# A change to a kernel

A Trainium2 kernel in Tile. Each change is traced through the code before it is run; then its result is given, and at the end why.

## The reference

~~~python
import math
import jax, jax.numpy as jnp
from jax import lax
import numpy as np
D_MODEL = 1024
BATCH = 1
SEQ = 256
DEPTH = 2
N_A = DEPTH // 2
N_B = DEPTH - N_A
N_DENSE = (DEPTH + 1) // 2
N_MOE = DEPTH // 2
CONV_WIDTH = 3
HEAD_DIM = 64
N_HEADS = D_MODEL // (2 * HEAD_DIM)
V_DIM = 2 * HEAD_DIM
D_FF = 256 * ((8 * D_MODEL // 3 + 255) // 256)
N_EXPERTS = 8
TOP_K = 2
D_FF_EXPERT = 7 * D_MODEL // 2
Q_BLOCK = 128
EPS = 1e-6
kernel_name = "yoco_shortconv_diffattn_moe"
def rmsnorm(x, g):
    xf = x.astype(jnp.float32)
    y = xf * lax.rsqrt(jnp.mean(xf * xf, axis=-1, keepdims=True) + EPS)
    return (y * g.astype(jnp.float32)).astype(x.dtype)
def lambda_init(layer_idx_1based):
    return 0.8 - 0.6 * math.exp(-0.3 * (layer_idx_1based - 1))
def swiglu(h, w_gu, w_down):
    gu = h @ w_gu
    g, u = jnp.split(gu, 2, axis=-1)
    return (jax.nn.silu(g) * u) @ w_down
def short_conv_mixer(h, w_in, conv_w, w_out):
    S = h.shape[1]
    bcv = h @ w_in
    b, c, v = jnp.split(bcv, 3, axis=-1)
    u = c * v
    up = jnp.pad(u, ((0, 0), (CONV_WIDTH - 1, 0), (0, 0)))
    z = up[:, 0:S] * conv_w[0]
    for j in range(1, CONV_WIDTH):
        z = z + up[:, j:j + S] * conv_w[j]
    return (b * z) @ w_out
def shared_kv(stream, ln_kv, w_kv, k_norm):
    Bsz, S, _ = stream.shape
    h = rmsnorm(stream, ln_kv)
    kv = h @ w_kv
    k = kv[..., :2 * N_HEADS * HEAD_DIM].reshape(Bsz, S, N_HEADS, 2, HEAD_DIM)
    k = rmsnorm(k, k_norm)
    v = kv[..., 2 * N_HEADS * HEAD_DIM:].reshape(Bsz, S, N_HEADS, V_DIM)
    return k, v
def diff_attention(h, k, v, w_q, q_norm, lam_params, sub_norm, w_o, lam_init):
    Bsz, S, _ = h.shape
    scale = HEAD_DIM ** -0.5
    q = (h @ w_q).reshape(Bsz, S, N_HEADS, 2, HEAD_DIM)
    q = rmsnorm(q, q_norm) * scale
    lp = lam_params.astype(jnp.float32)
    lam = (jnp.exp(jnp.sum(lp[0] * lp[1])) - jnp.exp(jnp.sum(lp[2] * lp[3])) + lam_init)
    n_blk = S // Q_BLOCK
    qb = q.reshape(Bsz, n_blk, Q_BLOCK, N_HEADS, 2, HEAD_DIM).transpose(1, 0, 2, 3, 4, 5)
    kpos = jnp.arange(S)
    def block(args):
        qi, bi = args
        s = jnp.einsum('bqhcd,bkhcd->bhcqk', qi, k).astype(jnp.float32)
        qpos = bi * Q_BLOCK + jnp.arange(Q_BLOCK)
        mask = kpos[None, :] <= qpos[:, None]
        s = jnp.where(mask, s, -jnp.inf)
        p = jax.nn.softmax(s, axis=-1)
        a = p[:, :, 0] - lam * p[:, :, 1]
        return jnp.einsum('bhqk,bkhe->bqhe', a.astype(v.dtype), v)
    o = lax.map(block, (qb, jnp.arange(n_blk)))
    o = o.transpose(1, 0, 2, 3, 4).reshape(Bsz, S, N_HEADS, V_DIM)
    o = rmsnorm(o, sub_norm) * (1.0 - lam_init)
    return o.reshape(Bsz, S, N_HEADS * V_DIM) @ w_o
def moe_swiglu(h, w_router, w_gu_e, w_down_e):
    logits = (h @ w_router).astype(jnp.float32)
    top_v, top_i = lax.top_k(logits, TOP_K)
    gates = jax.nn.softmax(top_v, axis=-1)
    combine = jnp.sum(jax.nn.one_hot(top_i, N_EXPERTS, dtype=jnp.float32) * gates[..., None], axis=-2)
    combine = combine.astype(h.dtype)
    out = jnp.zeros_like(h)
    for e in range(N_EXPERTS):
        out = out + combine[..., e:e + 1] * swiglu(h, w_gu_e[e], w_down_e[e])
    return out
def setup_inputs(seed: int = 0) -> dict:
    key = jax.random.key(seed)
    ks = jax.random.split(key, 24)
    D = D_MODEL
    f32 = jnp.float32
    def nrm(k, shape, scale):
        return jax.random.normal(k, shape, f32) * scale
    def gain(k, shape):
        return 1.0 + 0.02 * jax.random.normal(k, shape, f32)
    kv_width = 2 * N_HEADS * HEAD_DIM + N_HEADS * V_DIM
    return {
        "x": jax.random.normal(ks[0], (BATCH, SEQ, D), f32),
        "ln_mix": gain(ks[1], (DEPTH, D)),
        "ln_ffn": gain(ks[2], (DEPTH, D)),
        "conv_w_in": nrm(ks[3], (N_A, D, 3 * D), D ** -0.5),
        "conv_w": nrm(ks[4], (N_A, CONV_WIDTH, D), CONV_WIDTH ** -0.5),
        "conv_w_out": nrm(ks[5], (N_A, D, D), D ** -0.5),
        "ln_kv": gain(ks[6], (D,)),
        "w_kv": nrm(ks[7], (D, kv_width), D ** -0.5),
        "k_norm": gain(ks[8], (HEAD_DIM,)),
        "attn_w_q": nrm(ks[9], (N_B, D, 2 * N_HEADS * HEAD_DIM), D ** -0.5),
        "q_norm": gain(ks[10], (N_B, HEAD_DIM)),
        "lam_params": nrm(ks[11], (N_B, 4, HEAD_DIM), 0.1),
        "sub_norm": gain(ks[12], (N_B, V_DIM)),
        "attn_w_o": nrm(ks[13], (N_B, N_HEADS * V_DIM, D), (N_HEADS * V_DIM) ** -0.5),
        "ffn_w_gu": nrm(ks[14], (N_DENSE, D, 2 * D_FF), D ** -0.5),
        "ffn_w_down": nrm(ks[15], (N_DENSE, D_FF, D), D_FF ** -0.5),
        "router_w": nrm(ks[16], (N_MOE, D, N_EXPERTS), D ** -0.5),
        "moe_w_gu": nrm(ks[17], (N_MOE, N_EXPERTS, D, 2 * D_FF_EXPERT), D ** -0.5),
        "moe_w_down": nrm(ks[18], (N_MOE, N_EXPERTS, D_FF_EXPERT, D), D_FF_EXPERT ** -0.5),
    }
def reference(x, ln_mix, ln_ffn, conv_w_in, conv_w, conv_w_out, ln_kv, w_kv, k_norm,
              attn_w_q, q_norm, lam_params, sub_norm, attn_w_o, ffn_w_gu, ffn_w_down,
              router_w, moe_w_gu, moe_w_down):
    k_sh = None
    v_sh = None
    for i in range(DEPTH):
        h = rmsnorm(x, ln_mix[i])
        if i < N_A:
            x = x + short_conv_mixer(h, conv_w_in[i], conv_w[i], conv_w_out[i])
        else:
            j = i - N_A
            x = x + diff_attention(h, k_sh, v_sh, attn_w_q[j], q_norm[j], lam_params[j],
                                   sub_norm[j], attn_w_o[j], lambda_init(i + 1))
        h = rmsnorm(x, ln_ffn[i])
        if i % 2 == 0:
            x = x + swiglu(h, ffn_w_gu[i // 2], ffn_w_down[i // 2])
        else:
            x = x + moe_swiglu(h, router_w[i // 2], moe_w_gu[i // 2], moe_w_down[i // 2])
        if i == N_A - 1:
            k_sh, v_sh = shared_kv(x, ln_kv, w_kv, k_norm)
    return x
_drawn_inputs = setup_inputs
def setup_inputs(seed=0):
    import zlib
    import numpy as np
    out = dict(_drawn_inputs(seed))
    spreads = {}
    factors = {'ln_kv': 2.851, 'k_norm': 4.676, 'q_norm': 2.86, 'sub_norm': 3.72}
    for name, (base, spread) in spreads.items():
        noise = np.random.default_rng([zlib.crc32(name.encode()), seed]).standard_normal(out[name].shape)
        drawn = base * np.exp(spread * noise) if base else spread * noise
        out[name] = __import__('jax').numpy.asarray(drawn.astype(out[name].dtype))
    for name, factor in factors.items():
        out[name] = (out[name] * factor).astype(out[name].dtype)
    return out
~~~

## The kernel

This version passes the check below. Parts that the changes do not touch are left out, as marked.

~~~python
import math
from contextlib import ExitStack
from functools import partial
import concourse.bass as bass
import concourse.tile as tile
from concourse import mybir
from concourse._compat import with_exitstack
from concourse.masks import make_identity
F32 = mybir.dt.float32
F32R = mybir.dt.float32r
I32 = mybir.dt.int32
AF = mybir.ActivationFunctionType
ALU = mybir.AluOpType
AX = mybir.AxisListType
PSUM = bass.MemoryType.PSUM
P = 128
EPS = 1e-6
# ... lines 18 to 24 stand in the diff
SLOTS = GROUP * GROUPS
TURNS = [0, 5, 1, 2, 6, 3, 4, 7]
# ... lines 27 to 38 stand in the diff
    128.08, 128.09, 128.14, 128.15, 128.22, 128.24, 128.26, 128.28, 128.23, 128.25, 128.27, 128.29, 121.01, 128.16,
    128.21, 128.07, 128.2]
@with_exitstack
def trunk(ctx: ExitStack, tc: tile.TileContext, x, ln_mix, ln_ffn, conv_w_in, conv_w, conv_w_out,
          ln_kv, w_kv, k_norm, attn_w_q, q_norm, lam_params, sub_norm, attn_w_o, ffn_w_gu,
          ffn_w_down, router_w, moe_w_gu, moe_w_down, out):
    nc = tc.nc
    D = x.shape[2]
    KD = D // P
    NT = x.shape[1] // P
    NE = moe_w_gu.shape[1]
    FE = moe_w_down.shape[2]
    F = ffn_w_down.shape[1]
    PE, ACT, DVE = mybir.EngineType.PE, mybir.EngineType.Activation, mybir.EngineType.DVE
    LAM_INIT = 0.8 - 0.6 * math.exp(-0.3)
    assert NT == 2 and KD == 8
    const = ctx.enter_context(tc.tile_pool(name="const", bufs=1))
    small = ctx.enter_context(tc.tile_pool(name="small", bufs=4))
    psum = ctx.enter_context(tc.tile_pool(name="psum", bufs=4, space=PSUM))
    split = ctx.enter_context(tc.tile_pool(name="split", bufs=SPLIT))
    rawp = ctx.enter_context(tc.tile_pool(name="raw", bufs=RAW))
    hTp = ctx.enter_context(tc.tile_pool(name="hT", bufs=3))
    pairs = ctx.enter_context(tc.tile_pool(name="pairs", bufs=PAIRS))
    rooms = ctx.enter_context(tc.tile_pool(name="rooms", bufs=ROOMS))
    n_ = [0]
    def nm(s):
        n_[0] += 1
        return f"{s}_{n_[0]}"
    def room(*dims, dt=F32, pool=rooms):
        t = pool.tile([P, 2048], F32, tag="raw", name=nm("room"))
        t = t.bitcast(dt) if dt is not F32 else t
        names = "abc"[:len(dims)]
        spec = f"p ({' '.join(names)}) -> p {' '.join(names)}"
        return t[:, :math.prod(dims)].rearrange(spec, **dict(zip(names, dims)))
    def bank(tag="B"):
        return psum.tile([P, 512], F32, tag=tag, name=nm("ps" + tag))
    def bank3(tag="B"):
        return bank(tag).rearrange("p (a b) -> p a b", b=P)
    def col_src(w, c0, n):
        return w.rearrange("(k p) n -> p k n", p=P)[:, :, c0:c0 + n]
    def row_src(w, r0, n):
        return w[r0:r0 + n].rearrange("(k p) n -> p k n", p=P)
    def load(src, pieces=1, pool=None):
        if not isinstance(src, tuple):
            m = src.shape[1] // 2
            src = (src[:, :m], src[:, m:])
        got = []
        for part in src:
            a, b = part.shape[1:]
            v = room(a, b, pool=pool() if pool else rawp)
            s = a // pieces
            for i in range(pieces):
                nc.sync.dma_start(v[:, i * s:(i + 1) * s], part[:, i * s:(i + 1) * s])
            got += [v[:, i] for i in range(a)]
        return got
# ... lines 94 to 100 left out
    def quarter(v, g, place):
# ... lines 102 to 105 left out
        def to_hi(j=None):
            if j is None and g is None:
                nc.scalar.activation(hi[:, :n * b], whole, AF.Copy)
            else:
                for j in range(n) if j is None else [j]:
                    nc.scalar.activation(got[j][0], v[j], AF.Copy, scale=1.0 if g is None else g[:, j:j + 1])
# ... lines 112 to 122 left out
    def quarters(v, g=None):
        places.append(places.pop(0))
        per = max(1, 1024 // v[0].shape[1])
        return [quarter(v[i:i + per], None if g is None else g[:, i:i + per], place)
                for i, place in zip(range(0, len(v), per), places[0])]
    def halves(v, g=None, fine=False, pool=()):
        got = []
        for q, hi, lo in quarters(v, g):
# ... lines 131 to 139 left out
    def run_at(at, i):
        for p, f in at:
            if p == i:
                f()
    def cols(ps, xT, w, outer="k", at=()):
# ... lines 145 to 148 left out
        for i, (t, k) in enumerate(order):
            run_at(at, i)
            xh, xl = xT(t)
            mm3(ps[t][:, :w0], xh[:, k], xl[:, k], *w[k], k == 0, k == n - 1)
    def rows(acc, aT, w, first, last, outer="all", f0=0, at=(), cuts=CUTS):
        n = len(w)
        ts_, hs_ = range(len(acc)), range(len(cuts))
# ... lines 156 to 161 left out
        for i, (t, h, k) in enumerate(seq):
            run_at(at, i)
# ... lines 164 to 166 left out
            mm3(acc[t][h][:, :m], aT[t][0][:, f0 + k], aT[t][1][:, f0 + k], wh, wl,
                first and k == 0, last and k == n - 1)
    xs = [const.tile([P, D], F32, tag=f"x{t}", name=f"x{t}") for t in range(NT)]
    def load_x(t):
        nc.sync.dma_start(xs[t], x[0, t * P:(t + 1) * P, :])
    def rows_of(src):
        return src.rearrange("j (k p) -> (j k) p", p=P)
# ... lines 174 to 177 left out
    w_in0 = load(col_src(conv_w_in[0], 0, 512), 2)
    load_x(1)
    w_in1 = load(col_src(conv_w_in[0], D, 512))
# ... lines 181 to 184 left out
    for i, src in ((0, k_norm), (1, q_norm[0])):
        nc.sync.dma_start(vec_rows[6 * KD + i:6 * KD + i + 1].rearrange("o (c d) -> o c d", c=2),
                          bass.AP(tensor=src.tensor, offset=src.offset, ap=[[0, 1], [0, 2], [1, 64]]))
# ... lines 188 to 194 left out
    def turned(rows_, name):
        n = rows_.shape[0]
        got = const.tile([P, n], F32, tag=name, name=name)
        pw = bank()
# ... lines 199 to 201 left out
    pw = bank()
    for _ in range(WARM):
        nc.tensor.transpose(pw[:, :P], ident, ident)
    neg_lam = const.tile([P, 1], F32, tag="nlam", name="neg_lam")
    def late_consts():
        nc.vector.tensor_scalar(g_q, g_q, 64 ** -0.5, None, op0=ALU.mult)
# ... lines 208 to 217 left out
    def rstd_of(ss, n, scale, pre=None):
        r = small.tile([P, 16], F32, tag="rstd", name=nm("rstd"), bufs=6)[:, :n]
        if pre is not None:
            for _ in range(2):
                nc.gpsimd.tensor_tensor(ss, ss, pre, op=ALU.mult)
        nc.gpsimd.tensor_scalar(r, ss, scale, EPS, op0=ALU.mult, op1=ALU.add)
# ... lines 224 to 230 left out
    def evac_by(hi, lo, ps, g):
        nc.scalar.activation(hi, ps, AF.Copy, scale=g)
        nc.vector.scalar_tensor_tensor(lo, ps, g, hi.bitcast(F32), op0=ALU.mult, op1=ALU.subtract)
    def rms(xt):
        ss = small.tile([P, 1], F32, tag="ss", name=nm("ss"))
        nc.scalar.activation(misc[:, 1], xt, AF.Square, accum_out=ss)
        return rstd_of(ss, 1, 1.0 / D)
    def new_T():
        t = room(2, KD, P, dt=F32R, pool=hTp)
        return t[:, 0], t[:, 1]
    def untransposed(t):
        return t.rearrange("p k n -> p (k n)")
    def residual(acc, t, h):
        s = slice(h * 512, h * 512 + 512)
        nc.vector.tensor_add(xs[t][:, s], acc[t][h], xs[t][:, s])
    def accs(n=NT):
        return [[bank("A") for _ in range(2)] for _ in range(n)]
    class Norm:
        def __init__(self):
            self.hT, self.r = {}, {}
        def half(self, t, b, acc=None):
            if acc:
                residual(acc, t, b)
            if b == 0:
                self.hT[t] = new_T()
# ... lines 256 to 262 left out
        def turn(self, t, b, acc=None):
            def run():
                with tc.high_priority():
                    self.half(t, b, acc)
            return run
        def rms(self, t):
            def run():
                self.r[t] = rms(xs[t])
            return run
    w = conv_w_in[0]
    N = Norm()
    mix = turned(mix_rows, "mix")
    N.half(0, 0)
    N.half(0, 1)
    g_mix0, g_mix1 = mix[:, :KD], mix[:, KD:]
# ... lines 278 to 280 left out
    z_ = [room(2, KD, P, dt=F32R) for _ in range(NT)]
    zT = [(z[:, 0], z[:, 1]) for z in z_]
    bc_, uz_ = room(2, NT, 512), room(2, NT, 512)
    def in_tile(c0, at=(), v=None):
        ps = [bank("A") for _ in range(NT)]
        cols(ps, N.of, halves(load(col_src(w, c0, 512)) if v is None else v, g_mix0), "t", at)
        return ps
    def to_T(src, dst):
        pt = bank3()
        for k in range(4):
            nc.tensor.transpose(pt[:, k], src[:, k * P:(k + 1) * P], ident)
# ... lines 292 to 294 left out
    def conv(h, t, u):
        def run():
            to_T(u[t], uT[:, 4 * h:4 * h + 4, t * P:(t + 1) * P])
            z = uz_[:, 1, t].rearrange("p (j n) -> p j n", n=P)
            for j in range(4):
                k = 4 * h + j
                nc.scalar.activation(z[:, j], uT[:, k, t * P:(t + 1) * P], AF.Copy, scale=cw[2][:, k:k + 1])
# ... lines 302 to 308 left out
    def scaled(ps, i):
        got = [bc_[:, i, t] for t in range(NT)]
        for t in range(NT):
            nc.scalar.activation(got[t], ps[t], AF.Copy, scale=N.r[t])
        return got
    at = [(CONV[0], N.turn(1, 0)), (CONV[1], N.turn(1, 1)), (CONV[2], N.rms(0)), (CONV[3], N.rms(1))]
    for h in range(2):
        b = scaled(in_tile(h * 512, at, None if h else w_in0), 0)
        c = scaled(in_tile(D + h * 512, [(5, to_bT(h, 0, b)), (11, to_bT(h, 1, b))],
                           None if h else w_in1), 1)
        if h == 0:
            vec = turned(vec_rows, "vec")
            g_ffn0, g_ffn1, *cw, g_kv = (vec[:, i * KD:(i + 1) * KD] for i in range(6))
            g_k, g_q, g_o = (vec[:, 6 * KD + i:6 * KD + i + 1] for i in range(3))
        pv = in_tile(2 * D + h * 512)
        u = []
        for t in range(NT):
            ut = uz_[:, 0, t]
            nc.vector.scalar_tensor_tensor(ut, pv[t], N.r[t], c[t], op0=ALU.mult, op1=ALU.mult)
            u.append(ut)
        at = [(3, conv(h, 0, u)), (6, conv(h, 1, u))]
    late_consts()
    acc = accs()
    rows(acc, zT, halves(load(row_src(conv_w_out[0], 0, 512))), True, False, "hh", 0,
         at=[(2, conv(1, 0, u)), (4, conv(1, 1, u))])
    N = Norm()
    rows(acc, zT, halves(load(row_src(conv_w_out[0], 512, 512))), False, True, "hh", 4,
         at=[(10, N.turn(0, 0, acc)), (12, N.turn(0, 1, acc))])
# ... lines 337 to 346 left out
    aT_ = [room(2, 2, 512, dt=F32R) for _ in range(2)]
# ... lines 348 to 350 left out
    for gi, (f, n) in enumerate(groups):
        pg = [bank() for _ in range(NT)]
        v = halves(load(col_src(ffn_w_gu[0], f, n)), g_ffn0)
        if gi == 0:
            cols(pg, N.of, v, "t", [(1, N.turn(1, 0, acc)), (3, N.turn(1, 1, acc)), (8, N.rms(0)),
                                    (12, N.rms(1))])
            acc = accs()
        else:
            cols(pg, N.of, v)
        act = []
        for t in range(NT):
            a = act_[:, 2 * (gi % 2) + t]
            nc.scalar.activation(a[:, :n], pg[t][:, :n], AF.Silu, scale=N.r[t])
            act.append(a)
        pu = [bank() for _ in range(NT)]
        cols(pu, N.of, halves(load(col_src(ffn_w_gu[0], F + f, n)), g_ffn0))
        for t in range(NT):
            nc.vector.scalar_tensor_tensor(act[t][:, :n], pu[t][:, :n], N.r[t], act[t][:, :n],
# ... lines 369 to 373 left out
        if pend:
            rows(acc, pend[0], halves(load(row_src(ffn_w_down[0], pend[1], pend[2]))), gi == 1, False,
                 at=[(4, turn_act)])
# ... lines 377 to 380 left out
    rows(acc, pend[0], halves(load(row_src(ffn_w_down[0], pend[1], pend[2]))), False, True, "hh",
         at=[(10, N2.turn(0, 0, acc)), (12, N2.turn(0, 1, acc))])
    N = N2
# ... lines 384 to 386 left out
    heads = [room(2, 4, NT * P, dt=F32R) for _ in range(3)]
    weights = [None, room(4, 2, NT * P)]
    probs = [None, room(2, 8, P, dt=F32R)]
    values = [room(4, 512, dt=F32R, pool=pairs) for _ in range(2)]
# ... lines 391 to 397 left out
    class Normed:
# ... lines 399 to 406 left out
        def scale(self):
            g, w = self.groups, self.width
            self.kn = local.tile([P, 512], F32, tag="act", name=nm("kn"), bufs=3)
            nc.vector.tensor_tensor(self.kn.rearrange("p (g w) -> p g w", w=w),
                                    self.ps.rearrange("p (g w) -> p g w", w=w),
                                    self.r[:, :, None].to_broadcast([P, g, w]), op=ALU.mult)
        def turn(self, g, hi, lo):
            pt = bank3()
            for k in range(4):
                nc.tensor.transpose(pt[:, k], self.kn[:, k * P:(k + 1) * P], ident)
            evac_by(hi, lo, pt, g)
    class Heads:
        def __init__(self, ps, g, room):
            self.ps, self.g, self.n = ps, g, {}
            self.h, self.l = room[:, 0], room[:, 1]
        def norm(self, t):
            def run():
                self.n[t] = Normed(self.ps[t], 8, 64, N.r[t].to_broadcast([P, 8]))
            return run
        def scale(self, t):
            return lambda: self.n[t].scale()
        def turn(self, t):
            s = slice(t * P, (t + 1) * P)
            return lambda: self.n[t].turn(self.g, self.h[:, :, s], self.l[:, :, s])
    def value(ps, t, room):
        return lambda: evac_by(room[:, 2 * t], room[:, 2 * t + 1], ps[t], N.r[t])
    class Softmax:
        def __init__(self, q, k, t):
            self.q, self.k, self.t, self.nk = q, k, t, (t + 1) * P
            self.mx = small.tile([P, 8], F32, tag="mx", name=nm("mx"))
            self.sm = {}
        def scores(self, h0, n):
            q, k, nk = self.q, self.k, self.nk
            qs = slice(self.t * P, (self.t + 1) * P)
            def run():
                ps = [bank(), bank()]
                for h in range(h0, h0 + n):
                    for c in range(2):
                        d = slice(c * 64, c * 64 + 64)
                        mm3(ps[c][:, (h - h0) * nk:(h - h0 + 1) * nk], q.h[d, h, qs], q.l[d, h, qs],
                            k.h[d, h, :nk], k.l[d, h, :nk], True, True)
                for h in range(h0, h0 + n):
                    for c in range(2):
                        s = weights[self.t][:, h, c]
                        nc.vector.tensor_tensor_reduce(
                            out=s, in0=ps[c][:, (h - h0) * nk:(h - h0 + 1) * nk], in1=mask[:, 2 * P - nk:],
                            scale=1.0, scalar=-3.0e38, op0=ALU.add, op1=ALU.max,
                            accum_out=self.mx[:, 2 * h + c:2 * h + c + 1])
                        self.sm[h, c] = s
            return run
        def join(self):
            nmx = small.tile([P, 8], F32, tag="nmx", name=nm("nmx"))
            nc.vector.tensor_scalar(nmx, self.mx, -1.0, None, op0=ALU.mult)
            se = small.tile([P, 8], F32, tag="se", name=nm("se"))
            for h in range(4):
                for c in range(2):
# ... lines 463 to 468 stand in the diff
            nc.vector.reciprocal(c, se[:, 1::2])
            nc.vector.scalar_tensor_tensor(c, c, neg_lam, se[:, 0::2], op0=ALU.mult, op1=ALU.mult)
            self.c = c
        def combine(self):
            c = self.c
            p0, p1 = (weights[self.t][:, :, i] for i in range(2))
            for h in range(4):
                nc.scalar.activation(self.sm[h, 1], self.sm[h, 1], AF.Copy, scale=c[:, h:h + 1])
            nc.gpsimd.tensor_tensor(p0, p0, p1, op=ALU.add)
        def turn(self):
            n = self.t + 1
            self.ph, self.pl = probs[self.t][:, 0], probs[self.t][:, 1]
            for b in range(n):
                pt = bank3()
                for j in range(4):
                    h, kb = divmod(4 * b + j, n)
                    nc.tensor.transpose(pt[:, j], self.sm[h, 0][:, kb * P:(kb + 1) * P], ident)
                evac(self.ph[:, 4 * b:4 * b + 4], self.pl[:, 4 * b:4 * b + 4], pt)
    mixed = {}
    def mix(sm, v, i):
        def run():
            n = sm.t + 1
            po = bank()
            for h in range(4):
                s = slice(h * P, (h + 1) * P)
                for kb in range(n):
                    vh, vl = v[:, 2 * kb], v[:, 2 * kb + 1]
                    mm3(po[:, s], sm.ph[:, h * n + kb], sm.pl[:, h * n + kb], vh[:, s], vl[:, s],
                        kb == 0, kb == n - 1)
            mixed[i, sm.t] = Normed(po, 4, P, sm.r)
        return run
    def out_s(i, t):
# ... lines 501 to 539 stand in the diff
    def new_room():
        if len(ring_) < len(ORDER):
            i = ORDER[len(ring_)]
            ring_.append(last_x if len(ring_) == ORDER.rindex("X") else room(2048, pool={"X": rooms, "Y": pairs, "B": rawp, "S": split, "H": hTp}[i]))
        ring[0] += 1
        return ring_[(ring[0] - 1) % len(ORDER)]
    def by_rows(t):
        return t.rearrange("p (i n) -> p i n", i=2)
    def gate_up_rooms(w, f, n, up):
        src = w.rearrange("(k p) (two n) -> two k p n", p=P, two=2)[up][:, :, f:f + n]
        return [[(slice(0, n), src[k])] for k in range(KD)]
    def down_rooms(w, f, n, apart=False):
        src = w[f:f + n].rearrange("(r p i) n -> r p i n", p=P, i=2)
        if apart:
            return [[(slice(i * D, i * D + D), src[r][:, i]) for i in range(2)] for r in range(n // 256)]
        return [[(None, src[r])] for r in range(n // 256)]
    def load_room(parts):
        r = new_room()
        for c, src in parts:
            nc.sync.dma_start(by_rows(r) if c is None else r[:, c], src)
        return r
    def in_order(experts_, fast=False):
        late_, later_ = [], []
        for j, (gu, down) in enumerate(experts_):
            for f, n in chunks:
                m = len(late_) // 2
                yield from gate_up_rooms(gu, f, n, 0)
                yield from late_[:m]
                yield from gate_up_rooms(gu, f, n, 1)
                yield from late_[m:] or later_
                later_ = []
                late_ = down_rooms(down, f, n, fast and j == NE - 1 and f + n == FE)
                if fast and j + f == 0:
                    yield from late_[:AT_FIRST]
                    later_ = late_[AT_FIRST:]
                    late_ = []
        yield from late_
    numbers = {}
    def weights_of(e):
        if e == 0:
            return moe_w_gu[0, 0], moe_w_down[0, 0]
        return tuple(w[0, bass.ds(numbers[e], 1)].rearrange("o d n -> (o d) n") for w in (moe_w_gu, moe_w_down))
    def all_rooms():
        return in_order((weights_of(e) for e in range(NE)), True)
    srcs = all_rooms()
# ... lines 585 to 590 stand in the diff
    info = [small.tile([P, 2], F32, tag=f"info{t}", name=f"info{t}", bufs=1) for t in range(NT)]
    for t in range(NT):
        nc.gpsimd.iota(info[t][:, :1], pattern=[[1, 1]], base=t * P + 1, channel_multiplier=1,
                       allow_small_or_imprecise_dtypes=True)
    dram = ctx.enter_context(tc.tile_pool(name="dram", bufs=1, space=bass.MemoryType.DRAM))
    before = dram.tile([NT * P, D], F32, name="before")
    ones = local.tile([P, P], F32, tag="ones", name="ones", bufs=1)
    nc.gpsimd.memset(ones, 1.0)
    lower = local.tile([P, NE, NE], F32, tag="lower", name="lower", bufs=1)
    nc.gpsimd.memset(lower, 1.0)
    nc.gpsimd.affine_select(lower, lower, pattern=[[1, NE], [-1, NE]], compare_op=ALU.is_ge, fill=0.0,
                            base=-1, channel_multiplier=0)
    last_x = room(2048)
    hf = [untransposed(i).bitcast(F32) for i in new_T()]
    keep = room(2, 1024).rearrange("p a b -> p (a b)")
    tri = keep[:, 15 * P:]
    nc.gpsimd.affine_select(tri, ones, pattern=[[1, P]], compare_op=ALU.is_ge, fill=0.0, base=-1,
                            channel_multiplier=-1)
    posm = local.tile([P, NT, NE], F32, tag="posm", name="posm", bufs=1)
    gate = local.tile([P, NT, NE], F32, tag="gate", name="gate", bufs=1)
    ranks = {}
    def lights(key, p=slice(0, P)):
        n = p.stop - p.start
        other = key[p, None, :].to_broadcast([n, NE, NE])
        own = key[p, :, None].to_broadcast([n, NE, NE])
        gt = small.tile([P, NE, NE], F32, tag="gt", name=nm("gt"), bufs=2)
        nc.vector.tensor_tensor(gt[p], other, own, op=ALU.is_gt)
        eq = small.tile([P, NE, NE], F32, tag="eq", name=nm("eq"), bufs=2)
        nc.vector.tensor_tensor(eq[p], other, own, op=ALU.is_equal)
        nc.vector.tensor_mul(eq[p], eq[p], lower[p])
        nc.vector.tensor_add(gt[p], gt[p], eq[p])
        ranks[0] = rank = small.tile([P, NE], F32, tag="rank", name=nm("rank"))
# ... lines 623 to 626 left out
    class Route:
# ... lines 628 to 635 left out
        def turn(self, b):
            self.pt = bank3()
            for k in range(4):
                nc.tensor.transpose(self.pt[:, k], xs[self.t][:, (4 * b + k) * P:(4 * b + k + 1) * P], ident)
        def turned(self, b):
            nc.scalar.activation(self.hf[:, 4 * b:4 * b + 4], self.pt, AF.Copy)
        def rms(self):
            for b in range(2):
                nc.scalar.activation(hf[0][:, :512], xs[self.t][:, b * 512:b * 512 + 512], AF.Square,
                                     accum_out=self.ss[:, b:b + 1])
            nc.gpsimd.tensor_tensor(self.ss[:, 0:1], self.ss[:, 0:1], self.ss[:, 1:2], op=ALU.add)
            self.rstd = rstd_of(self.ss[:, 0:1], 1, 1.0 / D)
            nc.gpsimd.tensor_copy(info[self.t][:, 1:], self.rstd)
        def products(self, b):
            if b == 0:
                self.pl = bank()
# ... lines 652 to 668 left out
        def place(self):
            pp = bank()
# ... lines 671 to 707 left out
    class Gather:
# ... lines 709 to 724 left out
        def out(self, b):
            for j in range(self.n):
# ... lines 727 to 729 left out
                else:
                    nc.scalar.activation(dst, self.ps[b][:, j], AF.Copy, scale=g)
        def turn(self, pb, t, groups):
            o = local.tile([P, P], F32, tag="oh", name=nm("oh"))
            nc.vector.tensor_scalar(o, iota[:, :P], self.pos[t], None, op0=ALU.is_equal)
            self.oh[t] = o
            if groups < GROUPS:
                twice_of(o)
                o = twice
            nc.tensor.transpose(pb[:, t * P:(t + 1) * P], o, ident)
# ... lines 740 to 756 left out
    class Fetch:
# ... lines 758 to 786 left out
            nc.gpsimd.indirect_dma_start(out=rows_[:m], out_offset=None, in_=before[:, :],
                                         in_offset=bass.IndirectOffsetOnAxis(ap=number[:m, :1], axis=0))
        def scale(self):
            self.way = local.tile([P, NT * P], F32, tag="back", name=nm("back"))
            nc.vector.tensor_scalar(self.way, iota, self.mine, None, op0=ALU.is_equal)
            m = self.groups * GROUP
            nc.scalar.activation(rows_[:m], rows_[:m], AF.Copy, scale=self.got[:m, 1:2])
        def turn(self, b):
            pt = misc_[b].rearrange("p (k n) -> p k n", n=P)
            for k in range(4):
                nc.tensor.transpose(pt[:, k], rows_[:, (4 * b + k) * P:(4 * b + k + 1) * P], ident)
            for k in range(4):
                dst, g = self.xe[:, 4 * b + k], g_ffn1[:, 4 * b + k:4 * b + k + 1]
                if k % 2:
                    nc.vector.tensor_scalar(dst, pt[:, k, :SLOTS], g, None, op0=ALU.mult)
                else:
                    nc.scalar.activation(dst, pt[:, k, :SLOTS], AF.Copy, scale=g)
        def first_steps(self):
            return [self.one_hot, self.numbers]
        def last_steps(self):
            return [lambda: (self.scale(), self.turn(0)), lambda: self.turn(1)]
    def pos_of(e):
        return [posm[:, t, e:e + 1] for t in range(NT)]
    xe_ = [keep[:, i * KD * SLOTS:(i + 1) * KD * SLOTS].rearrange("p (k s) -> p k s", s=SLOTS) for i in range(2)]
    every = keep[:, 2 * KD * SLOTS:2 * KD * SLOTS + GROUPS * P].rearrange("p (g n) -> p g n", n=P)
    twice = keep[:, 15 * P:]
    acc2 = accs()
    with tc.manual_schedule(engines={PE, ACT, DVE}):
        W0, W1 = way
        g0 = Gather(pos_of(0), [], AT_ONCE)
        for q in w_[0]:
            q[1]()
# ... lines 819 to 826 stand in the diff
            for _ in range(3 if n == 0 else 0):
                nc.tensor.transpose(pw[:, :P], ident, ident)
            for _ in range(n):
                nc.tensor.matmul(pw[:, :256], ident, xs[0][:, :256], start=True, stop=True)
        gu_, misc_ = [], []
        def take_banks():
            gu_.extend(bank("A") for _ in range(GROUPS))
            misc_.append(bank("A"))
            g0.banks += gu_ + misc_
        events += sorted(zip(ROUTE, (
            *(partial(f, b) for w in way for f in (w.residual, w.turn, w.turned, w.products) for b in range(2)),
            *(f for w in way for f in (w.rms, w.choose, w.place, w.placed, w.gates, w.gated)),
            *(partial(g0.one_hot, t) for t in range(NT)),
            *(partial(g0.products, b, t) for t in range(NT) for b in range(0, KD, AT_ONCE)),
            *(partial(g0.out, b) for b in range(0, KD, AT_ONCE)),
            *(partial(warm, n) for n in N_WARM), take_banks, way[-1].fits)),
            key=lambda e: e[0])
        rows(acc2, oT, of_(7), False, True, "kh", 4, at(7))
        fetch(4)
        run_at(at(8), 0)
    misc_.append(bank("B"))
    acc_ = [bank("B") for _ in range(GROUPS)]
    for g, (a, n) in enumerate(((0, P // 2), (0, P // 2), (P // 2, GROUP))):
        nc.gpsimd.tensor_copy(every[:, g].rearrange("p (j s) -> p j s", s=n),
                              ident[:, None, a:a + n].to_broadcast([P, P // n, n]))
    aT_e = [local.tile([P, 512], F32, tag="a" + i, name=nm("a" + i), bufs=1) for i in "hlm"]
    H = P // 2
    y_, rows_ = (untransposed(t).bitcast(F32) for t in new_T())
    nc.gpsimd.memset(y_[SLOTS:], 0.0)
    nc.gpsimd.memset(rows_[SLOTS:], 0.0)
    class Expert:
        def __init__(self, gather, gates, groups):
            self.gather, self.xe, self.gates, self.groups = gather, gather.xe, gates, range(groups)
        def wide(self, n, rooms_of, at=()):
# ... lines 861 to 863 left out
            for k in range(KD):
                r = rooms_of()
                run_at(at, k)
# ... lines 867 to 872 left out
        def gated(self, n):
            h = n // 4
            self.s = []
            for g in self.groups:
                s = local.tile([P, 512], F32, tag="act", name=nm("act"), bufs=3)
                r = self.gather.r
                nc.scalar.activation(s[:, :h], gu_[g][:, :h], AF.Silu, scale=1.0 if r is None else r[:, g:g + 1])
# ... lines 880 to 889 left out
        def turn(self, n):
            h = n // 4
            for g in reversed(self.groups):
                ps = (misc_ + gu_[2:])[g]
                for c in range(h // P):
                    of = slice(c // 2 * 2 * P + c % 2, (c // 2 + 1) * 2 * P, 2) if n == 2048 else slice(c * P, c * P + P)
                    nc.tensor.transpose(ps[:, c * P:(c + 1) * P], self.s[g][:, of], ident)
                if g == 1:
                    nc.vector.tensor_copy(aT_e[g][:, :h], ps[:, :h])
                else:
                    nc.scalar.activation(aT_e[g][:, :h], ps[:, :h], AF.Copy)
# ... lines 901 to 907 left out
        def down_last(self, n, rooms_of):
            m = n // P
            for i in range(m):
                if i % 2 == 0:
                    r = rooms_of()
                for h in range(2):
                    for g in self.groups:
                        j = 2 * h + (i + g) % 2
                        c = i % 2 * D + h * 512
# ... lines 917 to 931 left out
        def down(self, n, part, rooms_of, first=False, last=False):
            for i in part:
                r = rooms_of()
                for g in self.groups:
                    for j in range(4):
                        c = j % 2 * D + j // 2 * 512
                        nc.tensor.matmul(acc_[g][32 * j:32 * j + 32], self.block(n, g, 2 * i + j % 2), r[:, c:c + 512],
                                         start=first and i == 0, stop=last and i == part[-1])
# ... lines 940 to 954 left out
    def store(c=0, n=D):
        for t in range(NT):
            queue = nc.scalar if t and c + n == D else nc.sync
            queue.dma_start(out[0, t * P:(t + 1) * P, c:c + n], xs[t][:, c:c + n])
    def experts(todo, slots, rooms_of, gates, groups_of, late=None):
        seq = [(e, i) for e in todo for i in range(len(chunks))]
        pend, later, ex = None, [], {}
        for e, i in seq:
            n = chunks[i][1]
            at = {0: [], 1: []}
            if i == 0:
                ex[e] = Expert(slots.pop(e), gates(e), groups_of(e))
            else:
                at[0] += later
            if e == 0 and i == 0:
                at[0] += [*(partial(g0.turn, misc_[1], t, groups_of(0)) for t in range(NT)), lambda: g0.back(misc_[1], groups_of(0)),
                          lambda: None, lambda: g0.factors(misc_[0])]
            if 0 <= e < NE - 1:
                if i == 0:
                    nxt = Fetch([by_turn[t][:, 0, e + 1:e + 2] for t in range(NT)], groups_of(e + 1))
                    at[1] += ([lambda: None] * 3 if e == 0 else []) + nxt.first_steps()
                if i == 1:
                    at[1] += nxt.last_steps()
                    slots[e + 1] = nxt
            def behind(half):
                if pend == () and half:
                    x.down(chunks[0][1], range(AT_FIRST, chunks[0][1] // 256), rooms_of)
                if pend:
                    pe, pi = pend
                    m = chunks[pi][1] // 256
                    part = range(half * (m // 2), (half + 1) * (m // 2))
                    ex[pe].down(chunks[pi][1], part, rooms_of, pi == 0, half == 1 and pi == len(chunks) - 1)
            x = ex[e]
            x.wide(n, rooms_of, [(2 + j, f) for j, f in enumerate(at[0])])
# ... lines 989 to 992 left out
            x.wide(n, rooms_of, [(2 + j, f) for j, f in enumerate(at[1])])
            x.act(n)
            behind(1)
            x.turn(n)
# ... lines 997 to 1021 left out
    def late():
# ... lines 1023 to 1027 left out
        key = small.tile([P, NE], F32, tag="key", name="key", bufs=1)
        nc.vector.tensor_copy(key[:, 1:], cnt[:, 1:])
        nc.vector.memset(key[:, :1], 2.0 * NT * P)
        light = lights(key)
# ... lines 1032 to 1053 left out
    fetch(len(ORDER) - len(ahead))
# ... lines 1055 to 1063 left out
    given, there = list(ahead), (ring[0], list(xe_))
    def program(groups):
        ring[0], xe_[:] = there
        ahead, srcs = list(given), all_rooms()
        for _ in given:
# ... lines 1069 to 1074 left out
    def overflow():
        for more in range(0, NT * P - (GROUPS - 1) * GROUP, SLOTS):
            ctr = small.tile([P, 1], F32, tag="ctr", name=nm("ctr"), bufs=1)
            nc.vector.memset(ctr, 1.0)
            with tc.For_i(0, NE, 1) as i:
# ... lines 1080 to 1082 left out
                after = small.tile([P, NT, NE], F32, tag="after", name=nm("after"), bufs=1)
# ... lines 1084 to 1086 left out
                for j, src in enumerate((after, gate)):
                    nc.vector.tensor_tensor(pg_[:, j], src, me[:, None, :].to_broadcast([P, NT, NE]), op=ALU.mult)
# ... lines 1089 to 1091 left out
                todo = list(in_order([(gu, down)]))
# ... lines 1093 to 1107 left out
_INS = ['x', 'ln_mix', 'ln_ffn', 'conv_w_in', 'conv_w', 'conv_w_out', 'ln_kv', 'w_kv', 'k_norm', 'attn_w_q',
        'q_norm', 'lam_params', 'sub_norm', 'attn_w_o', 'ffn_w_gu', 'ffn_w_down', 'router_w', 'moe_w_gu',
# ... lines 1110 to 1131 left out
~~~

## The check

Each version is built for the chip and then run in the instruction-level simulator with its race detector on. The run must end, and the outputs must be finite and agree with the reference within bounds. A version can fail by a data race, a semaphore race, a deadlock, NaN or inf, wrong values, a read of memory that it has not written, or a refusal by the build. The simulator fills memory that was never written with NaN and refuses most reads of bytes that still belong to an earlier tile. Tile gives a tile its slot at its first write; tiles of one tag take their slots in the order in which the code first writes them, while other ready work may be reordered; a deadlock over slots is found when the kernel is built. The race detector takes semaphore waits and drains, with what follows from them, as order. Queue order serves between TensorE's matmuls and transposes, except in the row-tile case below; on another engine it does not order a compute instruction's write after an earlier compute instruction's read, whatever the distance. It also counts as data races, when nothing orders them, two engines on one PSUM bank and 32-partition quadrant, reads included; two matmuls from different row tiles of one tiling mode into one bank and quadrant; and two Pool instructions in which different Q7 cores both read or both write the same 16 partitions, the cores being counted from each operand's start partition. A wait on an engine's compute instruction covers its earlier compute instructions. Most reads of SBUF or PSUM bytes last written under another tensor's name are refused, padding included.

## Change 1, to the kernel above

~~~diff
--- before.py
+++ after.py
@@ -18,7 +18,7 @@
 NEG = -1e30
 CUTS = [(0, 512), (512, 512)]
 SPLIT, RAW, ROOMS, PAIRS = 4, 5, 7, 5
-ORDER = "BBYYYXXXBBXXBYYSSSSXHH"
+ORDER = "YYYBBXXXBBXXBYYSSSSXHH"
 WARM, N_WARM = 14, (0, 1, 1)
 GROUP, GROUPS, AT_ONCE = 32, 3, 2
 AT_FIRST = 6
@@ -27,12 +27,12 @@
 LIGHT = 5
 CONV = [6, 7, 10, 13]
 ATTENTION = [
-    0, 4, 7, 15, 9, 19.01, 21.01, 27.01, 26, 26.01, 27, 32.01, 32, 34, 39, 41, 42, 44, 49, 46, 46.01, 54, 55, 75.03,
-    68, 40, 53.02, 52, 70, 56, 63.01, 56.01, 64, 66.02, 72.01, 71, 75.02, 75.04, 75.05, 75.06, 76, 81.02, 86, 90.01,
-    89, 98, 72, 81.01, 92.01, 100, 76.01, 83, 82.01, 93, 92, 98.01, 96.01, 103, 103.01, 105.01, 105, 118, 10, 10.01,
-    11, 17.01, 17, 19, 20, 21, 27.02, 31, 27.03, 31.02, 31.01, 33, 37, 37.01, 41.01, 41.02, 48, 48.02, 48.01, 48.03,
-    53, 53.01, 61, 63, 63.02, 63.03, 64.01, 66.01, 66, 67, 75, 75.01, 78, 79, 79.01, 81, 82, 83.01, 89.01, 90, 94,
-    94.01, 94.02, 94.03, 95, 96, 105.02, 111, 111.01, 111.03, 111.02, 111.04, 114, 114.01]
+    0, 4, 7, 15, 9, 19.01, 21.01, 27.01, 26, 28, 27, 32.01, 32, 34, 39, 41, 42, 50, 53.5, 65, 46.01, 48.01, 53, 57,
+    66.3, 74, 77.5, 40, 49.5, 52, 70, 56, 63.01, 56.01, 64, 66.02, 72.01, 71, 75.02, 75.04, 76.5, 79, 84, 78.3,
+    81.02, 86, 89.5, 91.5, 89, 98, 72, 81.01, 88.5, 100, 77, 83, 82.01, 93, 92, 98.01, 96.01, 103, 102.5, 105.01,
+    105, 118, 10, 10.01, 11, 17.01, 17, 19, 20, 21, 27.02, 31, 27.03, 31.02, 31.01, 33, 37, 37.01, 41.01, 41.02, 44,
+    44.01, 46, 46.005, 48, 48.005, 58, 58.01, 60, 60.01, 62, 62.01, 64.01, 64.02, 75, 75.01, 76, 76.001, 78, 78.01,
+    80, 80.01, 90, 90.01, 94, 94.01, 94.02, 94.03, 95, 96, 105.02, 111, 111.01, 111.03, 111.02, 111.04, 114, 114.01]
 ROUTE = [
     121, 124, 122, 124.01, 122.01, 125, 124.02, 125.01, 124.03, 128.0, 125.03, 128.05, 127, 128.06, 128.02, 128.1,
     128.11, 125.02, 128.01, 128.03, 128.3, 128.31, 128.12, 128.13, 128.17, 128.18, 128.32, 128.33, 128.04, 128.19,
@@ -463,6 +463,9 @@
                     j = 2 * h + c
                     s = self.sm[h, c]
                     nc.scalar.activation(s, s, AF.Exp, bias=nmx[:, j:j + 1], accum_out=se[:, j:j + 1])
+            self.se = se
+        def joined(self):
+            se = self.se
             self.r = small.tile([P, 4], F32, tag=f"r{self.t}", name=nm("r"), bufs=2)
             nc.vector.reciprocal(self.r, se[:, 0::2])
             c = small.tile([P, 4], F32, tag="c", name=nm("c"))
@@ -501,39 +504,6 @@
         return lambda: mixed[i, t].scale()
     def out_T(i, t):
         return lambda: mixed[i, t].turn(g_o, oT[t][0][:, 4 * i:4 * i + 4], oT[t][1][:, 4 * i:4 * i + 4])
-    wq = attn_w_q[0]
-    src = [(w_kv, 0, g_kv), (wq, 0, g_mix1), (w_kv, 512, g_kv), (wq, 512, g_mix1), (w_kv, D, g_kv),
-           (w_kv, D + 512, g_kv)]
-    ps_ = [[bank("A") for _ in range(NT)] for _ in src]
-    w_ = [quarters(load(col_src(w, c, 512)), g) for w, c, g in src]
-    w_ += [quarters(load(row_src(attn_w_o[0], f, 512))) for f in (0, 512)]
-    k0, q0, k1, q1 = (Heads(ps_[i], g, heads[r]) for i, g, r in ((0, g_k, 0), (1, g_q, 1), (2, g_k, 2), (3, g_q, 0)))
-    s00, s01, s10, s11 = (Softmax(q, k, t) for q, k in ((q0, k0), (q1, k1)) for t in range(NT))
-    v0, v1 = values
-    oT = [new_T() for _ in range(NT)]
-    def part(i, j, f):
-        return lambda: w_[i][j][f]()
-    events = (
-        N.turn(1, 0, acc), N.turn(1, 1, acc), N.rms(0), N.rms(1),
-        k0.norm(0), k0.norm(1), k0.scale(0), k0.turn(0), k0.scale(1), k0.turn(1),
-        q0.norm(0), q0.norm(1), q0.scale(0), q0.turn(0), q0.scale(1), q0.turn(1),
-        s00.scores(0, 4), s00.join, s00.combine, s01.scores(0, 2), s01.scores(2, 2), s01.join, s01.combine,
-        s00.turn, s01.turn,
-        k1.norm(0), k1.norm(1), k1.scale(0), k1.turn(0), k1.scale(1), k1.turn(1),
-        q1.norm(0), q1.norm(1), q1.scale(0), q1.turn(0), q1.scale(1), q1.turn(1),
-        s10.scores(0, 4), s10.join, s10.combine, s11.scores(0, 2), s11.scores(2, 2), s11.join, s11.combine,
-        s10.turn, s11.turn,
-        value(ps_[4], 0, v0), value(ps_[4], 1, v0), value(ps_[5], 0, v1), value(ps_[5], 1, v1),
-        mix(s00, v0, 0), mix(s01, v0, 0), out_s(0, 0), out_T(0, 0), out_s(0, 1), out_T(0, 1),
-        mix(s10, v1, 1), mix(s11, v1, 1), out_s(1, 0), out_T(1, 0), out_s(1, 1), out_T(1, 1),
-        *(part(i, j, f) for i in range(1, 8) for j in range(4) for f in (1, 2)))
-    events = list(zip(ATTENTION, events))
-    def at(i):
-        n = {8: 16, 10: 16}.get(i, 1)
-        return [((math.floor(p) - 16 * i) // n, f) for p, f in sorted(events, key=lambda e: e[0])
-                if 16 * i <= p < 16 * i + 16]
-    def of_(i):
-        return [p for q in w_[i] for p in q[0]]
     chunks = [(f, min(2048, FE - f)) for f in range(0, FE, 2048)]
     ring, ahead = [0], []
     ring_ = []
@@ -585,6 +555,41 @@
     def fetch(n):
         for _ in range(n):
             ahead.append(load_room(next(srcs)))
+    wq = attn_w_q[0]
+    src = [(w_kv, 0, g_kv), (wq, 0, g_mix1), (w_kv, 512, g_kv), (wq, 512, g_mix1), (w_kv, D, g_kv),
+           (w_kv, D + 512, g_kv)]
+    ps_ = [[bank("A") for _ in range(NT)] for _ in src]
+    w_ = [quarters(load(col_src(w, c, 512)), g) for w, c, g in src[:2]]
+    fetch(3)
+    w_ += [quarters(load(col_src(w, c, 512)), g) for w, c, g in src[2:]]
+    w_ += [quarters(load(row_src(attn_w_o[0], f, 512))) for f in (0, 512)]
+    k0, q0, k1, q1 = (Heads(ps_[i], g, heads[r]) for i, g, r in ((0, g_k, 0), (1, g_q, 1), (2, g_k, 2), (3, g_q, 0)))
+    s00, s01, s10, s11 = (Softmax(q, k, t) for q, k in ((q0, k0), (q1, k1)) for t in range(NT))
+    v0, v1 = values
+    oT = [new_T() for _ in range(NT)]
+    def part(i, j, f):
+        return lambda: w_[i][j][f]()
+    events = (
+        N.turn(1, 0, acc), N.turn(1, 1, acc), N.rms(0), N.rms(1),
+        k0.norm(0), k0.norm(1), k0.scale(0), k0.turn(0), k0.scale(1), k0.turn(1),
+        q0.norm(0), q0.norm(1), q0.scale(0), q0.turn(0), q0.scale(1), q0.turn(1),
+        s00.scores(0, 4), s00.join, s00.joined, s00.combine, s01.scores(0, 2), s01.scores(2, 2), s01.join, s01.joined, s01.combine,
+        s00.turn, s01.turn,
+        k1.norm(0), k1.norm(1), k1.scale(0), k1.turn(0), k1.scale(1), k1.turn(1),
+        q1.norm(0), q1.norm(1), q1.scale(0), q1.turn(0), q1.scale(1), q1.turn(1),
+        s10.scores(0, 4), s10.join, s10.joined, s10.combine, s11.scores(0, 2), s11.scores(2, 2), s11.join, s11.joined, s11.combine,
+        s10.turn, s11.turn,
+        value(ps_[4], 0, v0), value(ps_[4], 1, v0), value(ps_[5], 0, v1), value(ps_[5], 1, v1),
+        mix(s00, v0, 0), mix(s01, v0, 0), out_s(0, 0), out_T(0, 0), out_s(0, 1), out_T(0, 1),
+        mix(s10, v1, 1), mix(s11, v1, 1), out_s(1, 0), out_T(1, 0), out_s(1, 1), out_T(1, 1),
+        *(part(i, j, f) for i in range(1, 8) for j in range(4) for f in (1, 2)))
+    events = list(zip(ATTENTION, events))
+    def at(i):
+        n = {8: 16, 10: 16}.get(i, 1)
+        return [((math.floor(p) - 16 * i) // n, f) for p, f in sorted(events, key=lambda e: e[0])
+                if 16 * i <= p < 16 * i + 16]
+    def of_(i):
+        return [p for q in w_[i] for p in q[0]]
     iota = local.tile([P, NT * P], F32, tag="iota", name="iota", bufs=1)
     nc.gpsimd.iota(iota, pattern=[[1, NT * P]], base=1, channel_multiplier=0,
                    allow_small_or_imprecise_dtypes=True)
@@ -819,8 +824,7 @@
             q[2]()
         for i in range(6):
             cols(ps_[i], N.of, of_(i), "t", at(i))
-        fetch(2)
-        fetch(12)
+        fetch(11)
         rows(acc2, oT, of_(6), True, False, "hk", 0, at(6))
         def warm(n):
             pw = bank()
~~~

### Trace

1. Hunks in order.
   - `ORDER` moves its first three Y ahead of the first BB.
   - `ATTENTION` gets new times and four more entries.
   - `Softmax.join` is split: `self.se = se`, and `joined` does `r`, `c` (tags `r{t}`, `c`).
   - The attention set-up (`ps_`, `w_`, heads, `events`, `at`, `of_`) moves below `fetch`, with `fetch(3)` between the loads of `src[:2]` and `src[2:]` (pool `pairs`, sync queue).
   - `events` lists `joined` four times.
   - `fetch(2)`, `fetch(12)` become `fetch(11)`.

2. `ORDER`. Old and new each have 22 letters with the same multiset, and `rindex("X")` is 19 in both. The fetches give 3+11+4=18, formerly 2+12+4=18, so `ahead` ends equal. `fetch(3)` takes indices 0 to 2, YYY. `fetch(11)` takes 3 to 13: B B X X X B B X X B Y. The first 14 rooms are the same set as before.

3. Names at the new place. `fetch(3)` runs `new_room`, which names `last_x` only when `len(ring_) == 19`, so its later definition is not touched. `srcs` needs `chunks`, which stands earlier, and `weights_of(0)`, which needs no `numbers`. `g_mix1`, `acc`, `N`, `heads` and `values` exist earlier. The `quarters` calls keep their order, so the rotation of `places` is the same for each weight.

4. `ATTENTION` length, since `zip` would cut silently. Events: 4+6+6+9+2+6+6+9+2+4+6+6=66, plus 7·4·2=56 parts, makes 122. The list rows hold 24+20+20, then 2 more, which is 66; then 19+19+18=56. Total 122: every event has its time.

5. First layer of events. k0: norm 9 and 19.01, scale 21.01 and 26, turn 27.01 and 28. q0: norm 27, 32.01; scale 32, 39; turn 34, 41. `ps_[1][0]` is complete at 16+8=24, before 27. `s00.scores` at 42 follows turn 41 and 28. `s01.scores` at 46.01 and 48.01; join 53, joined 57, combine 66.3. `s00`: join 50, joined 53.5, combine 65, turn 74. Each reads what an earlier event wrote.

6. Second layer. k1: norm 40, 49.5; scale 52, 56; turn 70, 63.01. q1: norm 56.01, 64; scale 66.02, 71; turn 72.01, 75.02. `s10.scores` 75.04, join 76.5, joined 79, combine 84, turn 89. `s11`: 78.3, 81.02, join 86, joined 89.5, combine 91.5, turn 98. Values at 72, 81.01, 88.5, 100; the halves of `ps_[4]`, `ps_[5]` are complete at 72, 80, 88, 96. Mixes: 77 (after 74 and 72), 83 (after 77.5 and 81.01), 96.01 (after 89 and 88.5), 103 (after 98 and 100). `sm.r` is read by the mixes long after `joined`. The pairs out_s/out_T are 82.01/93, 92/98.01, 102.5/105.01, 105/118: ordered, with the out_T times unchanged, so `oT` meets the rows at the old points.

7. Are shared rooms overwritten too early? `weights[0]` is rewritten by `s10.scores` at 75.04, after `s00.turn` reads it at 74. `weights[1]` is rewritten at 78.3, after `s01.turn` at 77.5. `probs[0]` is rewritten at 89 after mix 77, `probs[1]` at 98 after mix 83. `heads[0]` passes from k0 to q1 at 72.01, after the last score read at 48.01. In each case reader precedes writer in program order, and Tile then adds the semaphore.

8. Weight parts. Quarter j of weight i, for w0 to w5, is last used at 16i+9+2j and first at 16i+2j. w3: hi 41.01, 44, 46, 48, with lows directly after; uses 48, 50, 52, 54. w4: 58, 60, 62, 64.01; uses 64, 66, 68, 70. w5: 75, 76, 78, 80; uses 80 to 86. w6 begins at 90 with use from 96. At 41.01 a slot freed by w2's quarter 0 needs the matmul at 41, which follows on PE without needing any later ScalarE work. No low is later than its first use.

9. B banks: is there a cycle? Mix 77 holds `po` until out_s at 82.01, while 77.5 takes two banks, 78.3 two and 81.02 two. With a strict rotation of four, the fifth tile would wait for 82.01, behind its own reads on VectorE. The old list tests this: `po` at 96.01 held until 103.01, with two banks at 98, one at 98.01 and another at 103, the fifth tile. That version builds, so any free slot serves. At 77.5 and 78.3 every live bank but `po` has its evacuation already issued, so the other three come free.

10. A banks and `kn`. `ps_[4]` takes slots released at 52 and 56, `ps_[5]` those of 66.02 and 71; `acc2` starts at 96 with those of 72 and 81.01, and its second half at 104 follows 100. `kn` (three buffers): scales 52, 56, 66.02, 71; turn 70 frees the first before 71 writes the fourth. `rstd` (six): two for `N.r`, and at most about three others.

11. Split of `join`. `se` stays live from join to joined, on a tag with four buffers; no more than two overlap. The operands of `reciprocal` and `scalar_tensor_tensor` are the same as before on the same engine. `joined` precedes each `combine`: 53.5<65, 57<66.3, 79<84, 89.5<91.5.

12. `fetch(3)` in `pairs` (five slots). The three Y rooms are now first written before `v0` (72) and `v1` (88.5). Three plus two fill the five. Could the sync queue stall there while w_[2:] stands behind it? A stall needs an older `pairs` tile released only by attention work from w_[2] on. Attention's printed `pairs` tiles are only `values`, whose first writes come later. Older holders, and what `quarter` takes, are in left-out lines. The old order filled the remaining three slots with Y while `v0`, `v1` held two, so three older slots do become free. Index 13, Y, waits for `v0`, released by mix 83, and index 14 for `v1`, released by mix 103: the same as in the old sequence.

13. B and X rooms. B still follows all `w_` loads into `rawp`, and index 12 stays the fifth B. X indices 5 to 7, 10 and 11 are unchanged, with heads free after 81.02 and the late turn still at 98. The later ring walks `ring_` by index, and Tile orders reuse per tile.

14. Weighing. No lost event, early overwrite or bank cycle was found. The riskiest access is the early Y DMA on the sync queue. Its slots are three beside the two of `values = [room(4, 512, dt=F32R, pool=pairs) ...]`, and the printed lines give no holder that needs later loads. The residual risk is a hidden user of `pairs`, which would show as a deadlock at build. The forecast is a pass.

Verdict before the run: it passes the check (chance of passing: 80 in 100).

### Result

The version passed the check. It also gave the right result on a Trainium2 chip.

## Why change 1 passed

A near version produced NaN or inf:

~~~text
NonfiniteError: dt.float32@psB_409_3186_set:[[512, 128], [1, 512]]_acted has 32512 nonfinite elements, 49.609375%
~~~

From that version to this one:

~~~diff
--- before.py
+++ after.py
@@ -29,5 +29,5 @@
 ATTENTION = [
     0, 4, 7, 15, 9, 19.01, 21.01, 27.01, 26, 28, 27, 32.01, 32, 34, 39, 41, 42, 50, 53.5, 65, 46.01, 48.01, 53, 57,
-    66.3, 74, 78.2, 40, 49.5, 52, 70, 56, 63.01, 56.01, 64, 66.02, 72.01, 71, 75.02, 75.04, 76.5, 79, 84, 76.6,
+    66.3, 74, 77.5, 40, 49.5, 52, 70, 56, 63.01, 56.01, 64, 66.02, 72.01, 71, 75.02, 75.04, 76.5, 79, 84, 78.3,
     81.02, 86, 89.5, 91.5, 89, 98, 72, 81.01, 88.5, 100, 77, 83, 82.01, 93, 92, 98.01, 96.01, 103, 102.5, 105.01,
     105, 118, 10, 10.01, 11, 17.01, 17, 19, 20, 21, 27.02, 31, 27.03, 31.02, 31.01, 33, 37, 37.01, 41.01, 41.02, 44,
~~~

Program order inside the shared room `weights[1]` is the place most easily broken. `Softmax.scores` writes `weights[self.t][:, h, c]`, and `Softmax.turn` transposes `self.sm[h, 0]`, which are slices of that same room. `s01` and `s11` both have t = 1, so `s01.turn` must run before `s11.scores` rewrites the room. By the zip of `ATTENTION` with `events`, the passing list puts `s01.turn` at 77.5 and `s11.scores(0, 2)` at 78.3.

The near version had 78.2 and 76.6. There, `s11.scores(0, 2)` had replaced the probabilities of heads 0 and 1 with masked raw scores before the transposes read them. Tile orders accesses as the program issues them, so the overwrite was synchronized and the data wrong.

The message fits. 32512 is 127 x 256: two heads of 128 columns, and every query row of the second block except the last, which masks no key. `scores(2, 2)` at 81.02 still came after the turn, so heads 2 and 3 stayed finite.

Likely, mask values of about -1e30 (`NEG`) entered `mix` as weights, and squaring in `Normed` overflowed. The mask fill and part of the body of `Normed` are left out, and the message names only a `psB` bank. The deciding rule comes from the code: the last read of a reused room must be issued before its next write.

The trace in hindsight. Step 7 decided it: "`weights[1]` is rewritten at 78.3, after `s01.turn` at 77.5" is exactly the order that the near version reversed. The recounts hold: 122 events and times, 18 fetches, and the `ORDER` letters.



Some steps rested on less than printed lines. Step 9's "any free slot serves" was inferred from the old list building, though some of the engines that `Normed` uses are left out. Step 10's "about three others" for `rstd` is a guess. Step 12 left older holders of `pairs` open. The pass shows that none of these stops this version; the chip's right result is separate evidence.

To carry over. When event times are retuned around a buffer shared by two passes, pair each time with its event and check that the earlier pass's last read, here `s01.turn`, is issued before the later pass's first write, here `s11.scores(0, 2)`. Tile synchronizes the issued order and does not correct it.
